# A change to a kernel

A Trainium2 kernel in Tile. Each change is traced through the code before it is run; then its result is given, and at the end why.

## The inputs

From the reference program:

~~~python
D_MODEL = 1024
BATCH = 1
SEQ = 512
DEPTH = 2
N_A_LAYERS = DEPTH // 2
N_B_LAYERS = DEPTH - N_A_LAYERS
CONV_WIDTH = 31
HEAD_DIM = 64
N_HEADS = D_MODEL // HEAD_DIM
N_KV_HEADS = N_HEADS // 4
GROUP = N_HEADS // N_KV_HEADS
WINDOW = 128
BLOCK = 128
N_BUCKETS = 32
MAX_DISTANCE = 128
D_FF = -(-8 * D_MODEL // (3 * 256)) * 256
EPS = 1e-6
NEG_INF = -1e30
kernel_name = "yoco_conformer_swa_sink_hybrid"
_drawn_inputs = setup_inputs
def setup_inputs(seed: int = 0) -> dict:
    key = jax.random.key(seed)
    ks = jax.random.split(key, 24)
    f32 = jnp.float32
    D, HD, KVD = D_MODEL, N_HEADS * HEAD_DIM, N_KV_HEADS * HEAD_DIM
    nrm = lambda k, shape, scale: jax.random.normal(k, shape, f32) * scale
    gain = lambda k, shape: 1.0 + 0.05 * jax.random.normal(k, shape, f32)
    return {
        "x": jax.random.normal(ks[0], (BATCH, SEQ, D), f32),
        "norm_mix": gain(ks[1], (DEPTH, D)),
        "norm_ffn": gain(ks[2], (DEPTH, D)),
        "conv_w_pw1": nrm(ks[3], (N_A_LAYERS, D, 2 * D), D ** -0.5),
        "conv_b_pw1": nrm(ks[4], (N_A_LAYERS, 2 * D), 0.02),
        "conv_w_dw": nrm(ks[5], (N_A_LAYERS, CONV_WIDTH, D), CONV_WIDTH ** -0.5),
        "conv_b_dw": nrm(ks[6], (N_A_LAYERS, D), 0.02),
        "conv_ln_g": gain(ks[7], (N_A_LAYERS, D)),
        "conv_ln_b": nrm(ks[8], (N_A_LAYERS, D), 0.02),
        "conv_w_pw2": nrm(ks[9], (N_A_LAYERS, D, D), D ** -0.5),
        "conv_b_pw2": nrm(ks[10], (N_A_LAYERS, D), 0.02),
        "norm_kv": gain(ks[11], (D,)),
        "w_kv": nrm(ks[12], (D, 2 * KVD), D ** -0.5),
        "w_q": nrm(ks[13], (N_B_LAYERS, D, HD), D ** -0.5),
        "w_o": nrm(ks[14], (N_B_LAYERS, HD, D), HD ** -0.5),
        "sinks": nrm(ks[15], (N_B_LAYERS, N_HEADS), 0.5),
        "rel_bias": nrm(ks[16], (N_BUCKETS, N_HEADS), 0.5),
        "ffn_w_up": nrm(ks[17], (DEPTH, D, 2 * D_FF), D ** -0.5),
        "ffn_w_down": nrm(ks[18], (DEPTH, D_FF, D), D_FF ** -0.5),
        "norm_final": gain(ks[19], (D,)),
    }
def setup_inputs(seed=0):
    import zlib
    import numpy as np
    out = dict(_drawn_inputs(seed))
    spreads = {}
    factors = {'conv_b_pw1': 3.659, 'conv_ln_b': 4.162, 'norm_kv': 4.739, 'sinks': 8.0}
    for name, (base, spread) in spreads.items():
        noise = np.random.default_rng([zlib.crc32(name.encode()), seed]).standard_normal(out[name].shape)
        drawn = base * np.exp(spread * noise) if base else spread * noise
        out[name] = __import__('jax').numpy.asarray(drawn.astype(out[name].dtype))
    for name, factor in factors.items():
        out[name] = (out[name] * factor).astype(out[name].dtype)
    return out
~~~

## The kernel

This version passes the check below.

~~~python
from contextlib import ExitStack
import numpy as np
import concourse.bass as bass
import concourse.tile as tile
from concourse import mybir
from concourse.masks import make_identity
from concourse._compat import with_exitstack
F32 = mybir.dt.float32
F32R = mybir.dt.float32r
AF = mybir.ActivationFunctionType
ALU = mybir.AluOpType
PSUM = bass.MemoryType.PSUM
DRAM = bass.MemoryType.DRAM
P = 128
D = 1024
S = 512
FF = 2816
KT = D // P
FT = FF // P
TAPS = 31
PAD = TAPS - 1
NH = 16
HD = 64
NBLK = S // P
BAND = 2 * P
NBUCKET = 32
EPS = 1e-6
NEG = -1e30
HALVES0 = ((0, 8), (8, 11))
HALVES1 = ((0, 6), (6, 11))
CONV0 = ((0, 14, 17),) * 6 + ((0, 12, 19), (16, 0, 15))
FULL = {("pw1", ct) for ct in range(KT)}
CONV1 = ((0, 18, 13),) * 8
RATE = 2.3
DIAGS = 1
Q_HEADS = [g * 8 + s * 4 + j for g in range(2) for j in range(4) for s in range(2)]
HEAD_COLS = np.concatenate([np.arange(h * HD, (h + 1) * HD) for h in Q_HEADS])
PARAM_COLS = {}
_c = 0
for _n, _k in (("mix0", 8), ("mix1", 8), ("ffn0", 8), ("ffn1", 8), ("b1", 16), ("bdw", 8),
               ("lng", 8), ("lnb", 8), ("b2", 8), ("kv", 8), ("fin", 8)):
    PARAM_COLS[_n] = _c
    _c += _k
NPARAM = _c
def chunk_plan():
    plan = []
    def pw2():
        for g in range(2):
            for kp in range(KT // 2):
                plan.append(("pw2", kp, g))
    def ffn(layer, lo, hi):
        for pair in range(lo, hi):
            for half in range(2):
                for which in range(2):
                    plan.append(("up", layer, pair, half, which))
        for g in range(2):
            for kp in range(lo, hi):
                plan.append(("down", layer, kp, g))
    for ct in range(KT):
        plan.append(("pw1", ct))
        plan.append(("pw1", KT + ct))
    for _ in range(2):
        pw2()
        ffn(0, *HALVES0[0])
    ffn(0, *HALVES0[1])
    for part in range(2):
        for half in range(2):
            plan.append(("kv", part, half))
    for g in range(2):
        for kp in range(KT // 2):
            plan.append(("q", kp, g))
    for part in range(2):
        for g in range(2):
            for kp in range(2):
                plan.append(("o", part * 2 + kp, g))
    ffn(1, *HALVES1[0])
    ffn(1, *HALVES1[1])
    return plan
PLAN = chunk_plan()
CHUNKS = list(dict.fromkeys(PLAN))
CHUNK_AT = {c: i for i, c in enumerate(CHUNKS)}
def lay_weights(w):
    out = np.empty((len(CHUNKS), P, 1024), np.float32)
    q = w["w_q"][0][:, HEAD_COLS]
    o = w["w_o"][0][HEAD_COLS, :]
    for i, c in enumerate(CHUNKS):
        if c[0] == "pw1":
            t = w["conv_w_pw1"][0][:, c[1] * P:(c[1] + 1) * P].reshape(KT, P, P)
        elif c[0] in ("kv", "up"):
            if c[0] == "kv":
                src, half, col = w["w_kv"], c[2], c[1] * 256
            else:
                src, half, col = w["ffn_w_up"][c[1]], c[3], c[4] * FF + c[2] * 256
            t = src[half * 512:(half + 1) * 512, col:col + 256].reshape(4, P, 256)
        else:
            src = {"pw2": w["conv_w_pw2"][0], "q": q, "o": o}.get(c[0])
            if src is None:
                src = w["ffn_w_down"][c[1]]
            kp, g = c[-2], c[-1]
            t = src[kp * 256:(kp + 1) * 256, g * 512:(g + 1) * 512].reshape(2, P, 512)
        out[i].reshape(P, t.shape[0], t.shape[2])[...] = t.transpose(1, 0, 2)
    return out
def lay_params(w):
    vecs = {
        "mix0": w["norm_mix"][0], "mix1": w["norm_mix"][1],
        "ffn0": w["norm_ffn"][0], "ffn1": w["norm_ffn"][1],
        "b1": w["conv_b_pw1"][0], "bdw": w["conv_b_dw"][0],
        "lng": w["conv_ln_g"][0], "lnb": w["conv_ln_b"][0],
        "b2": w["conv_b_pw2"][0], "kv": w["norm_kv"], "fin": w["norm_final"],
    }
    return np.concatenate([vecs[n].reshape(-1, P) for n in PARAM_COLS]).T.copy()
def band_onehot():
    dist = np.arange(128)
    half = NBUCKET // 2
    ratio = np.log(np.maximum(dist, 1).astype(np.float32) / half) / np.float32(np.log(128 / half))
    large = np.minimum(half + (ratio * (NBUCKET - half)).astype(np.int32), NBUCKET - 1)
    bucket = np.where(dist < half, dist, large)
    t = np.zeros((NBUCKET + 1, 3 * P), np.float32)
    t[NBUCKET, :] = 1.0
    for j in range(128, 256):
        t[NBUCKET, j] = 0.0
        t[bucket[255 - j], j] = 1.0
    return t
@with_exitstack
def hybrid_trunk(ctx: ExitStack, tc: tile.TileContext, xT, W, prm_in, wdw_in, sinks, relb, onehot, outT):
    nc = tc.nc
    cpool = ctx.enter_context(tc.tile_pool(name="const", bufs=1))
    quads = ctx.enter_context(tc.tile_pool(name="quads", bufs=11))
    wpool = ctx.enter_context(tc.tile_pool(name="wts", bufs=3))
    tmp = ctx.enter_context(tc.tile_pool(name="tmp", bufs=5))
    small = ctx.enter_context(tc.tile_pool(name="small", bufs=4))
    ps = ctx.enter_context(tc.tile_pool(name="ps", bufs=8, space=PSUM))
    dpool = ctx.enter_context(tc.tile_pool(name="dram", bufs=1, space=DRAM))
    ctr = [0]
    def uid(s):
        ctr[0] += 1
        return f"{s}{ctr[0]}"
    def bank():
        return ps.tile([P, 512], F32, tag="bank", name=uid("bank"))
    def quad(dt=F32R):
        return quads.tile([P, 4, 512], dt, tag="quad", name=uid("quad"))
    def temp():
        return tmp.tile([P, 512], F32, tag="tmp", name=uid("tmp"))
    def f32(ap):
        return ap.bitcast(F32)
    stream = {"dma": 0, "split": 0, "use": 0}
    raws, splits = {}, {}
    DMA_AHEAD, SPLIT_AHEAD = 6, 2
    lo_engine = [nc.vector]
    def load(upto):
        while stream["dma"] < min(len(PLAN), upto):
            i = stream["dma"]
            r = wpool.tile([P, 1024], F32, tag="raw", name=uid("raw"), bufs=4)
            nc.sync.dma_start(r, W[CHUNK_AT[PLAN[i]]])
            raws[i] = r
            stream["dma"] += 1
    def advance():
        u = stream["use"]
        load(u + DMA_AHEAD)
        while stream["split"] < min(len(PLAN), u + SPLIT_AHEAD):
            i = stream["split"]
            r = raws.pop(i)
            stream["split"] += 1
            if PLAN[i] in FULL:
                splits[i] = (r, None)
                continue
            hi = wpool.tile([P, 1024], F32R, tag="whi", name=uid("whi"))
            lo = wpool.tile([P, 1024], F32R, tag="wlo", name=uid("wlo"))
            nc.scalar.copy(hi, r)
            lo_engine[0].tensor_sub(lo, r, f32(hi))
            splits[i] = (hi, lo)
    background = []
    rate = [0]
    def tick(n):
        while n > 0 and background:
            if next(background[0], "end") == "end":
                background.pop(0)
            else:
                n -= 1
    def flush():
        tick(1 << 30)
    due = [0.0]
    def get(*key):
        advance()
        due[0] += rate[0]
        tick(int(due[0]))
        due[0] -= int(due[0])
        i = stream["use"]
        assert PLAN[i] == key, (PLAN[i], key)
        stream["use"] += 1
        hi, lo = splits.pop(i)
        n = {"pw1": 8, "kv": 4, "up": 4}.get(key[0], 2)
        sh = dict(a=n)
        return tuple(w and w.rearrange("p (a b) -> p a b", **sh) for w in (hi, lo))
    def mm3(out, w, x, start, stop):
        nc.tensor.matmul(out, w[0], x[0], start=start, stop=False)
        nc.tensor.matmul(out, w[0], x[1], start=False, stop=False)
        nc.tensor.matmul(out, w[1], x[0], start=False, stop=stop)
    class Act:
        def __init__(self, n, w=512):
            self.per = 2048 // w
            self.q = [tuple(quads.tile([P, self.per, w], F32R, tag="quad", name=uid("quad")) for _ in range(2))
                      for _ in range(-(-n // self.per))]
        def __getitem__(self, i):
            a, b = self.q[i // self.per]
            return a[:, i % self.per, :], b[:, i % self.per, :]
    h = [cpool.tile([P, 512], F32, tag=f"h{i}", name=f"h{i}") for i in range(KT)]
    prm = cpool.tile([P, NPARAM], F32, tag="prm", name="prm")
    nc.sync.dma_start(prm, prm_in)
    nc.sync.dma_start(h[0], xT[0])
    load(1)
    for i in range(1, KT):
        nc.sync.dma_start(h[i], xT[i])
        if i == 3:
            load(2)
    wdw = cpool.tile([P, KT, TAPS], F32, tag="wdw", name="wdw")
    nc.sync.dma_start(wdw, wdw_in)
    ident = cpool.tile([P, P], F32, tag="ident", name="ident")
    make_identity(nc, ident)
    ones_c = cpool.tile([P, 1], F32, tag="ones_c", name="ones_c")
    nc.gpsimd.memset(ones_c, 1.0)
    ones_m = cpool.tile([P, P], F32, tag="ones_m", name="ones_m")
    nc.gpsimd.memset(ones_m, 1.0)
    mean_m = cpool.tile([P, P], F32, tag="mean_m", name="mean_m")
    nc.gpsimd.memset(mean_m, 1.0 / D)
    mhalf = cpool.tile([P, 4], F32, tag="mhalf", name="mhalf")
    nc.gpsimd.memset(mhalf, -0.5)
    def col(name, i):
        c = PARAM_COLS[name] + i
        return prm[:, c:c + 1]
    warm = small.tile([P, 4], F32, tag="warm", name="warm")
    nc.scalar.copy(warm, mhalf)
    ALL = slice(0, S)
    HALF = (slice(0, 256), slice(256, 512))
    class Rms:
        def __init__(self, bc, tok=ALL, eng=None):
            self.acc = None
            self.bc, self.tok, self.w = bc, tok, tok.stop - tok.start
            self.eng = eng or nc.gpsimd
            self.stage = 0
        def add(self, t):
            sq = temp()[:, 0:self.w]
            nc.scalar.square(sq, t)
            if self.acc is None:
                self.acc = sq
            else:
                self.eng.tensor_add(sq, self.acc, sq)
                self.acc = sq
        def step1(self):
            if self.stage:
                return
            self.stage = 1
            n = self.w // P
            st = bank()
            for i in range(n):
                nc.tensor.matmul(st[:, i:i + 1], self.acc[:, i * P:(i + 1) * P], ones_c, start=True, stop=True)
            ms = small.tile([P, 4], F32, tag="ms", name=uid("ms"))
            nc.vector.tensor_scalar(ms[:, 0:n], st[:, 0:n], 1.0 / D, EPS, op0=ALU.mult, op1=ALU.add)
            self.rs = small.tile([P, 4], F32, tag="rs", name=uid("rs"))
            nc.gpsimd.tensor_tensor(self.rs[:, 0:n], ms[:, 0:n], mhalf[:, 0:n], op=ALU.pow)
            self.diag = temp()[:, 0:self.w]
            nc.vector.tensor_mul(self.diag.rearrange("p (n q) -> p n q", n=n),
                                 ident.unsqueeze(1).to_broadcast([P, n, P]),
                                 self.rs[:, 0:n].unsqueeze(2).to_broadcast([P, n, P]))
        def step2(self):
            self.step1()
            if self.stage == 2:
                return self.bc[:, self.tok]
            self.stage = 2
            pb = bank()[:, 0:self.w]
            nc.tensor.matmul(pb, ones_m, self.diag, start=True, stop=True)
            nc.scalar.copy(self.bc[:, self.tok], pb)
            return self.bc[:, self.tok]
    def new_bc():
        return tmp.tile([P, 512], F32, tag="rsbc", name=uid("rsbc"), bufs=2)
    def split_scaled(dst, src, g):
        nc.scalar.mul(dst[0], src, g)
        nc.vector.scalar_tensor_tensor(dst[1], src, g, f32(dst[0]), op0=ALU.mult, op1=ALU.subtract)
    def split(dst, src):
        nc.scalar.copy(dst[0], src)
        nc.vector.tensor_sub(dst[1], src, f32(dst[0]))
    def cut(pair, tok):
        return pair[0][:, tok], pair[1][:, tok]
    def down_group(keys, act_of, banks, on_step=None):
        nk = len(keys)
        for ci, (key, kts) in enumerate(keys):
            whi, wlo = get(*key)
            order = [(k, m) for k in range(2) for m in range(4)]
            if ci == nk - 1:
                order = [(k, m) for m in range(4) for k in range(2)]
            for k, m in order:
                sl = slice(m * P, (m + 1) * P)
                mm3(banks[m], (whi[:, k, sl], wlo[:, k, sl]), act_of(kts + k),
                    ci == 0 and k == 0, ci == nk - 1 and k == 1)
                if on_step is not None and ci < nk - 1 and m == 3:
                    on_step()
            if on_step is not None and ci == nk - 1:
                on_step()
                on_step()
    def ffn_part(layer, part, xg, tok, rms, on_h=None):
        lo, hi = (HALVES0, HALVES1)[layer][part]
        w = tok.stop - tok.start
        hid = Act(2 * (hi - lo), w)
        for pair in range(lo, hi):
            banks = [bank()[:, 0:w] for _ in range(4)]
            for half in range(2):
                for which in range(2):
                    whi, wlo = get("up", layer, pair, half, which)
                    order = [(k, m) for k in range(4) for m in range(2)]
                    if half == 1:
                        order = [(k, m) for m in range(2) for k in range(4)]
                    for k, m in order:
                        sl = slice(m * P, (m + 1) * P)
                        mm3(banks[which * 2 + m], (whi[:, k, sl], wlo[:, k, sl]), cut(xg[half * 4 + k], tok),
                            half == 0 and k == 0, half == 1 and k == 3)
                    if half == 0 and which == 1:
                        rms.step1()
            rs_bc = rms.step2()
            for m in range(2):
                t1, t2 = temp()[:, 0:w], temp()[:, 0:w]
                nc.vector.tensor_mul(t1, banks[m], rs_bc)
                nc.scalar.activation(t1, t1, AF.Silu)
                nc.vector.tensor_mul(t2, banks[2 + m], rs_bc)
                nc.gpsimd.tensor_mul(t2, t1, t2)
                split(hid[2 * (pair - lo) + m], t2)
        for g in range(2):
            banks = [bank()[:, 0:w] for _ in range(4)]
            down_group([(("down", layer, kp, g), 2 * (kp - lo)) for kp in range(lo, hi)],
                       lambda kt: hid[kt], banks)
            for m in range(4):
                t = h[g * 4 + m][:, tok]
                nc.vector.tensor_add(t, banks[m], t)
                if on_h is not None:
                    on_h(g * 4 + m)
    class Next:
        def __init__(self, gains, x=None, bc=None, tok=ALL):
            self.gains, self.tok = gains, tok
            self.x, self.rms = x, None
            self.bc = bc
        def on_h(self, i):
            if self.x is None:
                self.x = {self.gains[0]: Act(KT)}
            if self.rms is None:
                self.bc = new_bc() if self.bc is None else self.bc
                self.rms = Rms(self.bc, self.tok)
            g = self.gains[0]
            split_scaled(cut(self.x[g][i], self.tok), h[i][:, self.tok], col(g, i))
            self.rms.add(h[i][:, self.tok])
        def later(self):
            for g in self.gains[1:]:
                self.x[g] = Act(KT)
                for i in range(KT):
                    split_scaled(self.x[g][i], h[i], col(g, i))
                    yield
    r0 = Rms(new_bc())
    xr = Act(KT)
    xg = [q[:, i, :] for q in (quad(F32), quad(F32)) for i in range(4)]
    for i in range(KT):
        nc.vector.tensor_scalar(xg[i], h[i], col("mix0", i), None, op0=ALU.mult)
        split(xr[i], xg[i])
        if i == 0:
            advance()
    for i in range(KT):
        r0.add(h[i])
    with tc.tile_pool(name="conv", bufs=2) as cv:
        a_pad = []
        def pw1(ct):
            pa, pg = bank(), bank()
            def project(out, w, tok):
                for k in range(KT):
                    if w[1] is None:
                        nc.tensor.matmul(out[:, tok], w[0][:, k, :], xg[k][:, tok], start=k == 0, stop=k == KT - 1)
                    else:
                        mm3(out[:, tok], (w[0][:, k, :], w[1][:, k, :]), cut(xr[k], tok), k == 0, k == KT - 1)
            if ct < KT - 1:
                project(pa, get("pw1", ct), ALL)
                project(pg, get("pw1", KT + ct), ALL)
                flush()
                gate(ct, pa, pg, ALL)
            else:
                wa, wg = get("pw1", ct), get("pw1", KT + ct)
                flush()
                for tok in HALF:
                    qa, qg = (pa, pg) if tok.start == 0 else (bank(), bank())
                    project(qa, wa, tok)
                    project(qg, wg, tok)
                    gate(ct, qa, qg, tok)
                    if tok.start == 0:
                        yield
        def gate(ct, pa, pg, tok):
            w = tok.stop - tok.start
            if tok.start == 0:
                a = cv.tile([P, PAD + S], F32, tag=f"apad{ct}", name=uid("apad"), bufs=1)
                nc.gpsimd.memset(a[:, 0:PAD], 0.0)
                a_pad.append(a)
            a = a_pad[ct][:, PAD + tok.start:PAD + tok.stop]
            sig, ta = temp()[:, 0:w], temp()[:, 0:w]
            rs_bc = r0.step2()[:, tok]
            nc.vector.tensor_mul(sig, pg[:, tok], rs_bc)
            nc.vector.tensor_mul(ta, pa[:, tok], rs_bc)
            nc.scalar.activation(sig, sig, AF.Sigmoid, bias=col("b1", KT + ct))
            nc.vector.scalar_tensor_tensor(a, ta, col("b1", ct), sig, op0=ALU.add, op1=ALU.mult)
        dwhi = cv.tile([P, KT * TAPS], F32R, tag="dwhi", name="dwhi", bufs=1)
        dwlo = cv.tile([P, KT * TAPS], F32R, tag="dwlo", name="dwlo", bufs=1)
        neg_mean = cpool.tile([P, P], F32, tag="neg_mean", name="neg_mean")
        nc.gpsimd.memset(neg_mean, -1.0 / P)
        split((dwhi, dwlo), wdw.rearrange("p a b -> p (a b)"))
        last_dg = [quads.tile([P, CONV0[KT - 1][0], P], F32R, tag="quad", name=uid("dgq")) for _ in range(2)]
        def prebuild():
            n = CONV0[KT - 1][0]
            for j in range(0, n, 4):
                w = min(4, n - j)
                i = (KT - 1) * TAPS + j
                for dst, src in zip(last_dg, (dwhi, dwlo)):
                    nc.vector.tensor_mul(dst[:, j:j + w, :], ident.unsqueeze(1).to_broadcast([P, w, P]),
                                         f32(src[:, i:i + w]).unsqueeze(2).to_broadcast([P, w, P]))
        def diag(ct, j):
            if ct == KT - 1:
                return [q[:, j, :] for q in last_dg]
            pair = []
            for nm, src in (("dhi", dwhi), ("dlo", dwlo)):
                t = cv.tile([P, P], F32R, tag=nm, name=uid(nm), bufs=DIAGS)
                i = ct * TAPS + j
                nc.scalar.mul(t, ident, f32(src[:, i:i + 1]))
                pair.append(t)
            return pair
        W2 = 256
        class Conv:
            def __init__(self, ct, hf, n_pe, n_pool, n_dve):
                assert n_pe + n_pool + n_dve == TAPS
                self.a = a_pad[ct][:, hf * W2:(hf + 1) * W2 + PAD]
                self.ct, self.n_pe, self.n_pool = ct, n_pe, n_pool
            def tap(self, j):
                return wdw[:, self.ct, j:j + 1]
            def main(self, shift):
                a, n_pool = self.a, self.n_pool
                taps_d = list(range(self.n_pe + n_pool, TAPS))
                nd = len(taps_d)
                self.c = [cv.tile([P, W2], F32, tag=f"c{e}", name=uid("c")) for e in range(2)]
                self.acc, pi = None, 0
                for i, j in enumerate(taps_d):
                    while pi * nd < n_pool * (i + 1):
                        jp = self.n_pe + pi
                        pr = cv.tile([P, W2], F32, tag="pr", name=uid("pr"), bufs=4)
                        nc.scalar.mul(pr, a[:, jp:jp + W2], self.tap(jp))
                        if self.acc is not None:
                            nc.gpsimd.tensor_add(pr, self.acc, pr)
                        self.acc = pr
                        pi += 1
                    src, ci = a[:, j:j + W2], self.c[i % 2]
                    if i == 0:
                        nc.vector.tensor_scalar(ci, src, self.tap(j), col("bdw", self.ct), op0=ALU.mult, op1=ALU.add)
                    elif i == 1 and shift is None:
                        nc.vector.tensor_scalar(ci, src, self.tap(j), None, op0=ALU.mult)
                    else:
                        nc.vector.scalar_tensor_tensor(ci, src, self.tap(j), shift if i == 1 else ci,
                                                       op0=ALU.mult, op1=ALU.add)
                    if i == 0 and self.n_pe:
                        self.ax = [cv.tile([P, PAD + W2], F32R, tag=f"a{e}", name=uid("ax"), bufs=1) for e in range(2)]
                        split(self.ax, a)
                        self.dg = [diag(self.ct, k) for k in range(self.n_pe)]
                    yield
            def finish(self, yt):
                c, acc = self.c, self.acc
                if self.n_pe:
                    pc = bank()[:, 0:W2]
                    for j in range(self.n_pe):
                        mm3(pc, self.dg[j], cut(self.ax, slice(j, j + W2)), j == 0, j == self.n_pe - 1)
                    nc.vector.tensor_add(c[0], c[0], c[1])
                    if acc is not None:
                        nc.vector.tensor_add(c[0], acc, c[0])
                    nc.vector.tensor_add(yt, pc, c[0])
                else:
                    nc.gpsimd.tensor_add(c[0], c[0], acc)
                    nc.gpsimd.tensor_add(yt, c[0], c[1])
        class Half:
            def __init__(self, hf):
                self.hf = hf
                self.y = quads.tile([P, KT, W2], F32, tag="quad", name=uid("y"))
                self.sum = self.sqsum = self.shift = None
            def accumulate(self, name, acc, t, eng):
                if acc is None:
                    return t
                r = cv.tile([P, W2], F32, tag=name, name=uid(name))
                eng.tensor_add(r, acc, t)
                return r
            def main(self, ct, counts):
                self.cv = Conv(ct, self.hf, *counts)
                yield from self.cv.main(self.shift)
            def finish(self, ct):
                yt = self.y[:, ct, :]
                self.cv.finish(yt)
                if ct == 0:
                    return
                if ct == 1:
                    y0 = self.y[:, 0, :]
                    pm = bank()[:, 0:W2]
                    nc.tensor.matmul(pm, neg_mean, y0, start=True, stop=True)
                    self.shift = cv.tile([P, W2], F32, tag="shift", name=uid("shift"), bufs=1)
                    nc.scalar.copy(self.shift, pm)
                    nc.vector.tensor_add(y0, y0, self.shift)
                    nc.vector.tensor_add(yt, yt, self.shift)
                    self.sum = y0
                    self.sqsum = cv.tile([P, W2], F32, tag="sqsum", name=uid("sqsum"))
                    nc.scalar.square(self.sqsum, y0)
                sq = temp()[:, 0:W2]
                nc.scalar.square(sq, yt)
                last = ct == KT - 1
                self.sum = self.accumulate("ysum", self.sum, yt, nc.vector if last else nc.gpsimd)
                self.sqsum = self.accumulate("sqsum", self.sqsum, sq, nc.vector)
            def norm(self):
                bg = self.hf > 0
                st = bank()
                for n in range(2):
                    for e, src in enumerate((self.sum, self.sqsum)):
                        c = 2 * e + n
                        nc.tensor.matmul(st[:, c:c + 1], src[:, n * P:(n + 1) * P], ones_c, start=True, stop=True)
                mv = small.tile([P, 4], F32, tag="mv", name=uid("mv"))
                nc.vector.tensor_scalar(mv, st[:, 0:4], 1.0 / D, None, op0=ALU.mult)
                m2 = small.tile([P, 2], F32, tag="m2", name=uid("m2"))
                nc.vector.tensor_mul(m2, mv[:, 0:2], mv[:, 0:2])
                var = small.tile([P, 2], F32, tag="var", name=uid("var"))
                nc.vector.scalar_tensor_tensor(var, mv[:, 2:4], EPS, m2, op0=ALU.add, op1=ALU.subtract)
                if bg:
                    yield
                rr = small.tile([P, 4], F32, tag="rr", name=uid("rr"))
                nc.gpsimd.tensor_tensor(rr[:, 0:2], var, mhalf[:, 0:2], op=ALU.pow)
                nc.vector.tensor_mul(rr[:, 2:4], mv[:, 0:2], rr[:, 0:2])
                if bg:
                    yield
                dg = temp()
                nc.vector.tensor_mul(dg.rearrange("p (n q) -> p n q", n=4),
                                     ident.unsqueeze(1).to_broadcast([P, 4, P]),
                                     rr.unsqueeze(2).to_broadcast([P, 4, P]))
                if bg:
                    yield
                pb = bank()
                nc.tensor.matmul(pb, ones_m, dg, start=True, stop=True)
                if bg:
                    yield
                self.z = z = Act(KT, 256)
                for i in range(KT):
                    t = temp()[:, 0:256]
                    nc.vector.tensor_mul(t, self.y[:, i, :], pb[:, 0:256])
                    nc.vector.tensor_sub(t, t, pb[:, 256:512])
                    nc.scalar.activation(t, t, AF.Silu, scale=col("lng", i), bias=col("lnb", i))
                    split(z[i], t)
                    yield
        def pw2(z, nxt):
            for g in range(2):
                banks = [bank()[:, 0:256] for _ in range(4)]
                down_group([(("pw2", kp, g), 2 * kp) for kp in range(KT // 2)], lambda kt: z[kt], banks)
                for m in range(4):
                    i = g * 4 + m
                    t = h[i][:, nxt.tok]
                    nc.vector.scalar_tensor_tensor(t, banks[m], col("b2", i), t, op0=ALU.add, op1=ALU.add)
                    nxt.on_h(i)
        h0 = Half(0)
        rate[0] = 7
        for ct in range(KT):
            if ct > 0:
                background.append(h0.main(ct - 1, CONV0[ct - 1]))
            steps = pw1(ct)
            next(steps, None)
            if ct > 0:
                h0.finish(ct - 1)
            if ct == 1:
                prebuild()
        rate[0] = 0
        nc.scalar.activation(warm, a_pad[KT - 1][:, PAD:PAD + 4], AF.Silu)
        last = h0.main(KT - 1, CONV0[KT - 1])
        next(last)
        next(steps, None)
        for _ in last:
            pass
        h0.finish(KT - 1)
        for _ in h0.norm():
            pass
        h1 = Half(1)
        def second():
            for ct in range(KT):
                yield from h1.main(ct, CONV1[ct])
                h1.finish(ct)
                yield
            yield from h1.norm()
        background.append(second())
        rate[0] = RATE
        x0 = {"ffn0": Act(KT)}
        bc0 = new_bc()
        n0 = Next(("ffn0",), x0, bc0, HALF[0])
        pw2(h0.z, n0)
        ffn_part(0, 0, x0["ffn0"], HALF[0], n0.rms)
        flush()
        n1 = Next(("ffn0",), x0, bc0, HALF[1])
        pw2(h1.z, n1)
        ffn_part(0, 0, x0["ffn0"], HALF[1], n1.rms)
    class Both:
        def step1(self):
            pass
        def step2(self):
            return bc0
    nxt = Next(("kv", "mix1"))
    with tc.tile_pool(name="attn", bufs=2) as at:
        bias = at.tile([P, NH, BAND], F32, tag="bias", name="bias", bufs=1)
        lhs = at.tile([NBUCKET + 1, NH], F32, tag="lhs", name="lhs", bufs=1)
        oh = at.tile([NBUCKET + 1, 3 * P], F32, tag="oh", name="oh", bufs=1)
        sk = at.tile([P, NH], F32, tag="sk", name="sk", bufs=1)
        nc.sync.dma_start(sk, sinks.to_broadcast([P, NH]))
        nc.sync.dma_start(lhs[0:NBUCKET, :], relb)
        nc.sync.dma_start(oh, onehot)
        nc.vector.memset(lhs[NBUCKET:NBUCKET + 1, :], NEG)
        pf = bank()
        nc.tensor.matmul(pf[0:NH, 0:3 * P], lhs, oh, start=True, stop=True)
        fs = at.tile([NH, 3 * P], F32, tag="fs", name="fs", bufs=1)
        nc.vector.tensor_copy(fs, pf[0:NH, 0:3 * P])
        fd = dpool.tile([P, NH, 3 * P], F32, tag="fd", name="fd")
        nc.sync.dma_start(fd.rearrange("q h k -> h q k"), fs.unsqueeze(1).to_broadcast([NH, P, 3 * P]))
        nc.sync.dma_start(bias, bass.AP(tensor=fd.tensor, offset=fd.offset + 127,
                                        ap=[[NH * 3 * P - 1, P], [3 * P, NH], [1, BAND]]))
        ffn_part(0, 1, x0["ffn0"], ALL, Both(), nxt.on_h)
        x, rms = nxt.x, nxt.rms
        background.append(nxt.later())
        rate[0] = 2
        xkv = x["kv"]
        kq = quads.tile([P, 2, 2, 512], F32R, tag="quad", name="kq")
        vq = quads.tile([P, 2, 4, 256], F32R, tag="quad", name="vq")
        kb = [bank() for _ in range(2)]
        for half in range(2):
            whi, wlo = get("kv", 0, half)
            for k in range(4):
                for m in range(2):
                    sl = slice(m * P, (m + 1) * P)
                    mm3(kb[m], (whi[:, k, sl], wlo[:, k, sl]), xkv[half * 4 + k],
                        half == 0 and k == 0, half == 1 and k == 3)
        rms.step1()
        vb = [bank() for _ in range(4)]
        for half in range(2):
            whi, wlo = get("kv", 1, half)
            for k in range(4):
                xh, xl = xkv[half * 4 + k]
                for n in range(4):
                    ts = slice(n * P, (n + 1) * P)
                    mm3(vb[n][:, 0:256], (xh[:, ts], xl[:, ts]), (whi[:, k, :], wlo[:, k, :]),
                        half == 0 and k == 0, half == 1 and k == 3)
            if half == 0:
                rs_bc = rms.step2()
                rs = rms.rs
                for m in range(2):
                    t = temp()
                    nc.vector.tensor_mul(t, kb[m], rs_bc)
                    split((kq[:, 0, m, :], kq[:, 1, m, :]), t)
        flush()
        rate[0] = 0
        for n in range(4):
            t = temp()
            nc.vector.tensor_scalar(t[:, 0:256], vb[n][:, 0:256], rs[:, n:n + 1], None, op0=ALU.mult)
            split((vq[:, 0, n, :], vq[:, 1, n, :]), t[:, 0:256])
        qs = [None, None]
        os_ = [None, None]
        def q_evac(g, banks):
            qs[g] = (quad(), quad())
            for m in range(4):
                t = temp()
                nc.vector.scalar_tensor_tensor(t, banks[m], HD ** -0.5, rs_bc, op0=ALU.mult, op1=ALU.mult)
                split((qs[g][0][:, m, :], qs[g][1][:, m, :]), t)
        def unit(gp, g, n):
            off = HD * g
            rows = slice(off, off + HD)
            qt = slice(n * P, (n + 1) * P)
            k0 = max(n - 1, 0) * P
            nk = 1 if n == 0 else 2
            w = nk * P
            head0 = gp * 8 + g * 4
            sc = at.tile([P, 4, BAND], F32, tag="sc", name=uid("sc"))
            m4 = small.tile([P, 4], F32, tag="m4", name=uid("m4"))
            for hp in range(2):
                pb = bank().rearrange("p (a b) -> p a b", a=2)
                for e in range(2):
                    j = hp * 2 + e
                    qh, ql = qs[gp][0][rows, j, qt], qs[gp][1][rows, j, qt]
                    kh, kl = kq[rows, 0, gp, k0:k0 + BAND], kq[rows, 1, gp, k0:k0 + BAND]
                    mm3(pb[:, e, :], (qh, ql), (kh, kl), True, True)
                for e in range(2):
                    j = hp * 2 + e
                    nc.vector.tensor_tensor_reduce(
                        sc[:, j, 0:w], pb[:, e, 0:w], bias[:, head0 + j, BAND - w:BAND],
                        op0=ALU.add, op1=ALU.max, scale=1.0, scalar=sk[:, head0 + j:head0 + j + 1],
                        accum_out=m4[:, j:j + 1])
            yield
            nm = small.tile([P, 4], F32, tag="nm", name=uid("nm"))
            nc.vector.tensor_scalar(nm, m4, -1.0, None, op0=ALU.mult)
            es = small.tile([P, 4], F32, tag="es", name=uid("es"))
            nc.vector.tensor_sub(es, sk[:, head0:head0 + 4], m4)
            nc.scalar.activation(es, es, AF.Exp)
            sm = small.tile([P, 4], F32, tag="sm", name=uid("sm"))
            for j in range(4):
                nc.scalar.activation(sc[:, j, 0:w], sc[:, j, 0:w], AF.Exp, bias=nm[:, j:j + 1],
                                     accum_out=sm[:, j:j + 1])
            nc.vector.tensor_add(sm, sm, es)
            nc.vector.reciprocal(sm, sm)
            for j in range(4):
                nc.gpsimd.tensor_scalar(sc[:, j, 0:w], sc[:, j, 0:w], sm[:, j:j + 1], 0.0,
                                        op0=ALU.mult, op1=ALU.add)
            yield
            pts = []
            for kb_ in range(nk):
                pt = bank()
                for j in range(4):
                    nc.tensor.transpose(pt[:, j * P:(j + 1) * P], sc[:, j, kb_ * P:(kb_ + 1) * P], ident)
                hi = at.tile([P, 512], F32R, tag="pth", name=uid("pth"), bufs=2)
                lo = at.tile([P, 512], F32R, tag="ptl", name=uid("ptl"), bufs=2)
                nc.scalar.copy(hi, pt)
                nc.vector.tensor_sub(lo, pt, f32(hi))
                pts.append((hi, lo))
            yield
            po = bank()
            for kb_ in range(nk):
                blk = k0 // P + kb_
                vs = slice(gp * P, (gp + 1) * P)
                mm3(po, (vq[:, 0, blk, vs], vq[:, 1, blk, vs]), pts[kb_], kb_ == 0, kb_ == nk - 1)
            src = po[rows, :].rearrange("p (j q) -> p j q", j=4)
            if os_[gp] is None:
                os_[gp] = (quad(), quad())
            nc.scalar.copy(os_[gp][0][rows, :, qt], src)
            nc.vector.tensor_sub(os_[gp][1][rows, :, qt], src, f32(os_[gp][0][rows, :, qt]))
            yield
        def pipeline(gp):
            units = [unit(gp, g, n) for n in range(NBLK) for g in range(2)]
            done = 0
            for t in range(len(units) + 3):
                for d in (3, 2, 1, 0):
                    if 0 <= t - d < len(units):
                        next(units[t - d])
                yield
        def drain(it):
            for _ in it:
                pass
        xq = x["mix1"]
        banks = [bank() for _ in range(4)]
        down_group([(("q", kp, 0), 2 * kp) for kp in range(4)], lambda kt: xq[kt], banks)
        q_evac(0, banks)
        p0 = pipeline(0)
        banks = [bank() for _ in range(4)]
        down_group([(("q", kp, 1), 2 * kp) for kp in range(4)], lambda kt: xq[kt], banks,
                   on_step=lambda: next(p0, None))
        q_evac(1, banks)
        drain(p0)
        p1 = pipeline(1)
        nxt = Next(("ffn1",))
        for part in range(2):
            for g in range(2):
                banks = [bank() for _ in range(4)]
                down_group([(("o", part * 2 + kp, g), 2 * kp) for kp in range(2)],
                           lambda kt: (os_[part][0][:, kt, :], os_[part][1][:, kt, :]), banks,
                           on_step=(lambda: next(p1, None)) if part == 0 else None)
                for m in range(4):
                    i = g * 4 + m
                    nc.vector.tensor_add(h[i], banks[m], h[i])
                    if part == 1:
                        nxt.on_h(i)
            if part == 0:
                drain(p1)
    ffn_part(1, 0, nxt.x["ffn1"], ALL, nxt.rms)
    fin = Rms(new_bc())
    ffn_part(1, 1, nxt.x["ffn1"], ALL, nxt.rms, lambda i: fin.add(h[i]))
    rs_bc = fin.step2()
    for i in range(KT):
        t = temp()
        if i % 3 == 2:
            nc.scalar.mul(t, h[i], col("fin", i))
            nc.gpsimd.tensor_mul(t, t, rs_bc)
        else:
            nc.vector.scalar_tensor_tensor(t, h[i], col("fin", i), rs_bc, op0=ALU.mult, op1=ALU.mult)
        nc.sync.dma_start(outT[i], t)
def kernel(**inputs):
    import concourse.bacc as bacc
    from concourse.bass_utils import run_bass_kernel_spmd
    w = {k: np.asarray(v) for k, v in inputs.items()}
    arrays = {
        "in_xT_dram": np.ascontiguousarray(w["x"][0].T).reshape(KT, P, S),
        "in_W_dram": lay_weights(w),
        "in_prm_dram": lay_params(w),
        "in_wdw_dram": np.ascontiguousarray(
            w["conv_w_dw"][0].reshape(TAPS, KT, P).transpose(2, 1, 0)),
        "in_sinks_dram": np.ascontiguousarray(w["sinks"]),
        "in_relb_dram": np.ascontiguousarray(w["rel_bias"]),
        "in_onehot_dram": band_onehot(),
    }
    nc = bacc.Bacc("TRN2", target_bir_lowering=False, num_devices=1)
    args = [nc.dram_tensor(n, a.shape, mybir.dt.from_np(a.dtype), kind="ExternalInput").ap()
            for n, a in arrays.items()]
    args.append(nc.dram_tensor("out_0_dram", (KT, P, S), F32, kind="ExternalOutput").ap())
    with tile.TileContext(nc, schedule_with_timeline_sim=True) as tc:
        hybrid_trunk(tc, *args)
    r = run_bass_kernel_spmd(nc, [arrays], core_ids=[0])
    got = r.results[0]["out_0_dram"].reshape(D, S)
    return np.ascontiguousarray(got.T).reshape(1, S, D)
~~~

## The check

Each version is built for the chip and then run in the instruction-level simulator with its race detector on. The run must end, and the outputs must be finite and agree with the reference within bounds. A version can fail by a data race, a semaphore race, a deadlock, NaN or inf, wrong values, a read of memory that it has not written, or a refusal by the build. The simulator fills memory that was never written with NaN and refuses most reads of bytes that still belong to an earlier tile. Tile gives a tile its slot at its first write; tiles of one tag take their slots in the order in which the code first writes them, while other ready work may be reordered; a deadlock over slots is found when the kernel is built.

## Change 1, to the kernel above

~~~diff
--- before.py
+++ after.py
@@ -1,4 +1,4 @@
-from contextlib import ExitStack
+from contextlib import ExitStack, nullcontext
 import numpy as np
 import concourse.bass as bass
 import concourse.tile as tile
@@ -432,13 +432,17 @@
                 self.ct, self.n_pe, self.n_pool = ct, n_pe, n_pool
             def tap(self, j):
                 return wdw[:, self.ct, j:j + 1]
-            def main(self, shift):
+            def main(self, shift, after):
                 a, n_pool = self.a, self.n_pool
                 taps_d = list(range(self.n_pe + n_pool, TAPS))
                 nd = len(taps_d)
                 self.c = [cv.tile([P, W2], F32, tag=f"c{e}", name=uid("c")) for e in range(2)]
                 self.acc, pi = None, 0
                 for i, j in enumerate(taps_d):
+                    if after is not None and i < 2:
+                        ctx2 = tc.issue_after(after)
+                    else:
+                        ctx2 = nullcontext()
                     while pi * nd < n_pool * (i + 1):
                         jp = self.n_pe + pi
                         pr = cv.tile([P, W2], F32, tag="pr", name=uid("pr"), bufs=4)
@@ -448,13 +452,15 @@
                         self.acc = pr
                         pi += 1
                     src, ci = a[:, j:j + W2], self.c[i % 2]
-                    if i == 0:
-                        nc.vector.tensor_scalar(ci, src, self.tap(j), col("bdw", self.ct), op0=ALU.mult, op1=ALU.add)
-                    elif i == 1 and shift is None:
-                        nc.vector.tensor_scalar(ci, src, self.tap(j), None, op0=ALU.mult)
-                    else:
-                        nc.vector.scalar_tensor_tensor(ci, src, self.tap(j), shift if i == 1 else ci,
-                                                       op0=ALU.mult, op1=ALU.add)
+                    with ctx2:
+                        if i == 0:
+                            nc.vector.tensor_scalar(ci, src, self.tap(j), col("bdw", self.ct),
+                                                    op0=ALU.mult, op1=ALU.add)
+                        elif i == 1 and shift is None:
+                            nc.vector.tensor_scalar(ci, src, self.tap(j), None, op0=ALU.mult)
+                        else:
+                            nc.vector.scalar_tensor_tensor(ci, src, self.tap(j), shift if i == 1 else ci,
+                                                           op0=ALU.mult, op1=ALU.add)
                     if i == 0 and self.n_pe:
                         self.ax = [cv.tile([P, PAD + W2], F32R, tag=f"a{e}", name=uid("ax"), bufs=1) for e in range(2)]
                         split(self.ax, a)
@@ -474,8 +480,8 @@
                     nc.gpsimd.tensor_add(c[0], c[0], acc)
                     nc.gpsimd.tensor_add(yt, c[0], c[1])
         class Half:
-            def __init__(self, hf):
-                self.hf = hf
+            def __init__(self, hf, after=None):
+                self.hf, self.after = hf, after
                 self.y = quads.tile([P, KT, W2], F32, tag="quad", name=uid("y"))
                 self.sum = self.sqsum = self.shift = None
             def accumulate(self, name, acc, t, eng):
@@ -486,7 +492,7 @@
                 return r
             def main(self, ct, counts):
                 self.cv = Conv(ct, self.hf, *counts)
-                yield from self.cv.main(self.shift)
+                yield from self.cv.main(self.shift, self.after)
             def finish(self, ct):
                 yt = self.y[:, ct, :]
                 self.cv.finish(yt)
@@ -542,7 +548,9 @@
                 for i in range(KT):
                     t = temp()[:, 0:256]
                     nc.vector.tensor_mul(t, self.y[:, i, :], pb[:, 0:256])
-                    nc.vector.tensor_sub(t, t, pb[:, 256:512])
+                    sub = nc.vector.tensor_sub(t, t, pb[:, 256:512])
+                    if i == 3:
+                        self.gate_ins = sub
                     nc.scalar.activation(t, t, AF.Silu, scale=col("lng", i), bias=col("lnb", i))
                     split(z[i], t)
                     yield
@@ -567,16 +575,16 @@
             if ct == 1:
                 prebuild()
         rate[0] = 0
-        nc.scalar.activation(warm, a_pad[KT - 1][:, PAD:PAD + 4], AF.Silu)
         last = h0.main(KT - 1, CONV0[KT - 1])
         next(last)
         next(steps, None)
+        nc.scalar.activation(warm, a_pad[KT - 1][:, PAD + S - 4:], AF.Silu)
         for _ in last:
             pass
         h0.finish(KT - 1)
         for _ in h0.norm():
             pass
-        h1 = Half(1)
+        h1 = Half(1, h0.gate_ins.ins)
         def second():
             for ct in range(KT):
                 yield from h1.main(ct, CONV1[ct])
~~~

### Trace

1. The diff by hunks.
 - Import: `nullcontext` is added.
 - `Conv.main` takes `after`. For `i < 2` with `after` set, `ctx2 = tc.issue_after(after)`, otherwise `nullcontext()`.
 - The three vector forms that write `ci` (tags c0, c1, slots of 256 fp32) move inside `with ctx2`.
 - `Half.__init__` stores `after`, and `Half.main` passes it on.
 - `Half.norm` keeps the `tensor_sub` of i == 3 as `self.gate_ins`. It reads and writes a temp tile (tag tmp) and reads PSUM tile `pb`.
 - The `warm` activation moves after `next(steps, None)` and reads `a_pad[KT - 1][:, PAD + S - 4:]`.
 - `h1 = Half(1, h0.gate_ins.ins)`.

2. Import and signature. `Conv.main` has one caller, `self.cv.main(self.shift, self.after)`. `Half(0)` leaves `after=None`, so h0's trips use `nullcontext()` throughout. `with nullcontext()` traces the same instruction with no edge, and both names are bound before use. This hunk closes.

3. Is `ctx2` entered more than once, or held across a `yield`? Trip i = 0 of h1, ct = 0: CONV1 is (0, 18, 13), so nd = 13, and the `while pi * nd < n_pool * (i + 1)` loop runs for 0 < 18 and 13 < 18, giving two `pr` tiles. Then `with ctx2` encloses exactly one `tensor_scalar`, and the `yield` lies outside it. Trip i = 1: 26 < 36, one more `pr`, then one `scalar_tensor_tensor` or `tensor_scalar` under a fresh context. Trip i = 6: `ctx2` is a null context. Trip i = 12, the last: 18·13 = 234 taps bound, pi reaches 18, null context again. Each object is made fresh in its trip and entered once. Interleaved generators cannot leave it open, since no `yield` is inside. The `pr` multiplies on ScalarE and the adds on GpSimd stay outside and get no edge.

4. Which instructions get an edge? The edge goes to instructions on the engine of `ins`. The anchor is a vector instruction and so are the gated ones. For h1 there are 8 channel tiles × 2 = 16 gated instructions, all on VectorE. The edge is NoSync: it fixes their order relative to the anchor on one queue and adds no semaphore.

5. Could an existing data dependency be hidden by that NoSync edge, leaving an unordered pair? The anchor touches `t` (tag tmp, 256 columns) and reads `pb[:, 256:512]` (a bank). Gated instructions write `ci` (tags c0/c1 of pool `conv`), and read `a_pad`, `wdw`, `prm` and possibly `self.shift`. None of these bytes is a tmp slot or a PSUM bank. Trip i = 1 of ct ≥ 2 reads `shift`, a tile written by ScalarE from another `bank()`, and its semaphore dependency is on that copy, not on the anchor. Slot reuse in c0 and c1 waits for accesses of earlier `c` tiles, again not the anchor. There is no pair between anchor and gated instruction that needs a data edge, so none can be masked.

6. Is the anchor available when `Half(1, ...)` is evaluated? `for _ in h0.norm(): pass` exhausts the generator: i runs 0 to 7 and i == 3 assigns `self.gate_ins`. Only afterwards is `h0.gate_ins.ins` read. `h1.norm()` later sets `h1.gate_ins`, which nobody reads. The `.ins` field of the object that the builder call returns is not defined in the printed lines; nothing printed contradicts it, and the verdict does not rest on an unseen line. The value stored from `tensor_sub` is the same kind of object on which a completion increment can be attached, so it is not None.

7. Can the 16 edges close a cycle, and so a deadlock over slots? The anchor needs: h0's `y`, `pb` (matmul on `dg`), and a tmp slot. The tmp tag has 5 slots, first written in code order, so the temp for i = 3 waits only for temps written before it in code: norm's `dg`, i = 0 to 2, and earlier ones. Their readers, the ScalarE Silu and `split(z[i], t)` among them, precede h1 in the trace. The `z` quads (tag quad, 11 slots) and banks are likewise requested before `Half(1)`, whose `y` quad is first written in h1.finish(0). No input of the anchor is produced by h1 work. Gated instructions are all traced later than the anchor. Every edge therefore points backward in trace order, as do data edges.

8. Does holding c0 back while `pr` runs ahead jam the four `pr` slots? In ct = 0, `pr` tiles are multiplied by ScalarE and accumulated by GpSimd: `nc.gpsimd.tensor_add(pr, self.acc, pr)`. A slot is freed once the next add has read it, with no read of c0. For the final `acc`, the reader is `nc.gpsimd.tensor_add(c[0], c[0], acc)` in finish, which waits for c0, and c0 is released when the anchor has been placed. That wait ends.

9. Middle and last channel tiles, ct = 4 and 7: the anchor is long past in the vector queue, so the edge is already met. Tags c0 and c1 have two slots; the third tile waits for ct − 2's `finish`, traced before. Order is unchanged.

10. The moved `warm` activation. Who writes columns 538 to 541 of `a_pad[7]`? The tile has PAD + S = 30 + 512 = 542 columns, so the slice has 4, matching `warm` [P, 4]. At ct = 7, `pw1` yields after `tok.start == 0`, and its first gate writes columns 30 to 285. The second `next(steps, None)` runs HALF[1], whose gate writes `a_pad[ct][:, PAD + 256:PAD + 512]`, columns 286 to 541. The activation now stands after that call, so the write precedes it in the trace and Tile orders the ScalarE read after the VectorE write. Had it stood in its old place, those columns would be unwritten; it does not.

11. Neighbours of `warm` on ScalarE: it follows the last Sigmoid and precedes the remaining `last` trips, which issue multiplies for `pr`. CONV0[7] = (16, 0, 15) has no pool taps, so only splits and diagonals concern it. `warm`'s contents feed nothing else. Table choice changes only timing, as the Trainium skill's "ScalarE: Activation LUTs" puts each table load before an activation that needs it. The result stays the same.

12. Arithmetic: the three `ci` forms have identical operands and scalars; `split`, `finish`, `norm` are untouched, and `sub` is the same instruction given a name. No shape, tag or bank count moved.

13. Weighing: no step produced a fault. The riskiest new access is the `warm` read of columns 538 to 541, closed by `next(steps, None)` standing before it; the riskiest ordering is the 16 edges, closed by the anchor being traced and supplied entirely before h1. The remaining doubt is in how the builder takes `.ins`. The forecast is a pass.

Verdict before the run: it passes the check (chance of passing: 91 in 100).

### Result

The version passed the check.

## Why change 1 passed

A near version read memory that it had not written, or went out of bounds:

~~~text
RuntimeError: Attempt to read data for sbuf tensor apad228_1070 (id: 233) accessed memory that's uninitialized
~~~

From that version to this one:

~~~diff
--- before.py
+++ after.py
@@ -576,8 +576,8 @@
                 prebuild()
         rate[0] = 0
-        nc.scalar.activation(warm, a_pad[KT - 1][:, PAD + S - 4:], AF.Silu)
         last = h0.main(KT - 1, CONV0[KT - 1])
         next(last)
         next(steps, None)
+        nc.scalar.activation(warm, a_pad[KT - 1][:, PAD + S - 4:], AF.Silu)
         for _ in last:
             pass
~~~

The easiest place to break is the new source of the warm-up, `a_pad[KT - 1][:, PAD + S - 4:]`, columns 538 to 541 of a tile 542 wide. For ct = 7, `pw1` yields after the HALF[0] gate, which has written columns 30 to 285; the memset gave 0 to 29. The HALF[1] gate writes 286 to 541, and it is traced by the second `next(steps, None)`. In the passing version the `nc.scalar.activation(warm, ...)` stands after that call, so the reader finds a writer and Tile orders ScalarE behind VectorE.

The near version differs only in the place of that one line: it stood before `last = h0.main(...)`, where no writer of 538 to 541 had been traced. Its message names an `apad` tile read as "uninitialized"; that this is the ct = 7 tile follows from the differing line. The rule, from the code and the message, is that a read gets a dependency only on writes traced before it.

The `issue_after` edges hold too. Their anchor, the `tensor_sub` at i == 3, is traced when `h0.norm()` is exhausted, before `Half(1, h0.gate_ins.ins)`, and it needs nothing from h1. The edges are NoSync and replace no data dependency.

On a chip. No chip run of this version is shown, and a pass in the simulator leaves that open.

The trace in hindsight. The forecast was right. Step 10 decided it: 30 + 512 = 542 columns, with 538 to 541 written by the second-half gate before the moved read. It also foretold the near version's fault.

Step 11 is false where the remaining `last` trips "issue multiplies for `pr`": with CONV0[7] = (16, 0, 15) the test `pi * nd < 0` fails on every trip, so there are none. Its "only splits and diagonals concern it" also misplaces them: the split runs inside `next(last)`, ahead of the warm-up, and the diagonals come from `prebuild()`.

Step 6 rested on a guess about `.ins`. The result settles that the builder accepts it, and that the 16 edges close no cycle.

To carry over. When a helper read of a tile that a generator fills in halves is moved to other columns, find which `next()` traces their writer and check that the read stands after it.
